# Splitting of the merge-gate weight chunks shared between Pool and Vector, and the second merge gate and first LRU splits moved into the cut-batch loop

A Trainium2 kernel in raw Bass, reviewed for correctness before it was run.

## The reference

~~~python
import math
import jax, jax.numpy as jnp
from jax import lax
import numpy as np
D_MODEL = 2048
BATCH = 1
SEQ = 512
DEPTH = 1
CHUNK = 64
Q_BLOCK = 128
N_HEADS = 16
Q_LORA = 512
KV_LORA = 512
QK_NOPE = 128
QK_ROPE = 64
V_HEAD = 128
MLA_WIDTH = N_HEADS * V_HEAD
ROPE_THETA = 10000.0
LRU_WIDTH = D_MODEL
LRU_BLOCKS = 16
LRU_BLOCK_DIM = LRU_WIDTH // LRU_BLOCKS
CONV_K = 4
LRU_C = 8.0
PLE_DIM = 256
EPS = 1e-6
IN_SIZES = (Q_LORA, KV_LORA, QK_ROPE, MLA_WIDTH, LRU_WIDTH, LRU_WIDTH, D_MODEL, D_MODEL)
IN_TOTAL = sum(IN_SIZES)
IN_SPLITS = tuple(int(s) for s in np.cumsum(IN_SIZES)[:-1])
kernel_name = "hybrid_mla_rglru_gated_merge"
def rms_norm(x, g):
    xf = x.astype(jnp.float32)
    y = xf * lax.rsqrt(jnp.mean(xf * xf, axis=-1, keepdims=True) + EPS)
    return (y * g.astype(jnp.float32)).astype(x.dtype)
def rope_tables(positions):
    inv_freq = ROPE_THETA ** (-jnp.arange(0, QK_ROPE, 2, dtype=jnp.float32) / QK_ROPE)
    ang = positions.astype(jnp.float32)[..., None] * inv_freq
    return jnp.cos(ang), jnp.sin(ang)
def apply_rope(x, cos, sin):
    x1, x2 = jnp.split(x, 2, axis=-1)
    c = cos.astype(x.dtype)
    s = sin.astype(x.dtype)
    return jnp.concatenate([x1 * c - x2 * s, x2 * c + x1 * s], axis=-1)
def mla_branch(q_lat, kv_lat, k_rope_raw, gate, cos, sin, q_a_norm, w_q_b, kv_a_norm, w_kv_b, w_o):
    B, S, _ = q_lat.shape
    q = (rms_norm(q_lat, q_a_norm) @ w_q_b).reshape(B, S, N_HEADS, QK_NOPE + QK_ROPE)
    q_nope, q_rope = q[..., :QK_NOPE], q[..., QK_NOPE:]
    q_rope = apply_rope(q_rope, cos[:, :, None, :], sin[:, :, None, :])
    kv = (rms_norm(kv_lat, kv_a_norm) @ w_kv_b).reshape(B, S, N_HEADS, QK_NOPE + V_HEAD)
    k_nope, v = kv[..., :QK_NOPE], kv[..., QK_NOPE:]
    k_rope = apply_rope(k_rope_raw, cos, sin)
    scale = 1.0 / math.sqrt(QK_NOPE + QK_ROPE)
    n_blk = S // Q_BLOCK
    k_chunk = jnp.arange(S) // CHUNK
    qn_b = q_nope.reshape(B, n_blk, Q_BLOCK, N_HEADS, QK_NOPE).transpose(1, 0, 2, 3, 4)
    qr_b = q_rope.reshape(B, n_blk, Q_BLOCK, N_HEADS, QK_ROPE).transpose(1, 0, 2, 3, 4)
    def attend(args):
        qn, qr, blk = args
        s = (jnp.einsum('bqhd,bkhd->bhqk', qn, k_nope)
             + jnp.einsum('bqhr,bkr->bhqk', qr, k_rope)).astype(jnp.float32) * scale
        q_chunk = (blk * Q_BLOCK + jnp.arange(Q_BLOCK)) // CHUNK
        mask = k_chunk[None, :] <= q_chunk[:, None]
        s = jnp.where(mask[None, None], s, -jnp.inf)
        pr = jax.nn.softmax(s, axis=-1).astype(v.dtype)
        return jnp.einsum('bhqk,bkhd->bqhd', pr, v)
    o = lax.map(attend, (qn_b, qr_b, jnp.arange(n_blk)))
    o = o.transpose(1, 0, 2, 3, 4).reshape(B, S, MLA_WIDTH)
    return (o * jax.nn.silu(gate)) @ w_o
def causal_dwconv(x, w, b):
    S = x.shape[1]
    xp = jnp.pad(x, ((0, 0), (CONV_K - 1, 0), (0, 0)))
    y = xp[:, 0:S, :] * w[0]
    for k in range(1, CONV_K):
        y = y + xp[:, k:k + S, :] * w[k]
    return y + b
def rglru_branch(u, gate, conv_w, conv_b, w_rg, b_rg, w_ig, b_ig, lam, w_o):
    B, S, _ = u.shape
    xc = causal_dwconv(u, conv_w, conv_b)
    xh = xc.reshape(B, S, LRU_BLOCKS, LRU_BLOCK_DIM)
    r = jax.nn.sigmoid(jnp.einsum('bshi,hij->bshj', xh, w_rg).reshape(B, S, LRU_WIDTH) + b_rg)
    i = jax.nn.sigmoid(jnp.einsum('bshi,hij->bshj', xh, w_ig).reshape(B, S, LRU_WIDTH) + b_ig)
    log_a = (-LRU_C * r.astype(jnp.float32)) * jax.nn.softplus(-lam.astype(jnp.float32))
    a = jnp.exp(log_a)
    mult = jnp.sqrt(-jnp.expm1(2.0 * log_a))
    bterm = mult * (i * xc).astype(jnp.float32)
    def combine(lhs, rhs):
        a1, b1 = lhs
        a2, b2 = rhs
        return a1 * a2, a2 * b1 + b2
    _, h = lax.associative_scan(combine, (a, bterm), axis=1)
    h = h.astype(u.dtype)
    return (h * jax.nn.silu(gate)) @ w_o
def setup_inputs(seed: int = 0) -> dict:
    key = jax.random.key(seed)
    ks = jax.random.split(key, 32)
    f32 = jnp.float32
    def nrm(k, shape, fan_in):
        return jax.random.normal(k, shape, f32) * (fan_in ** -0.5)
    def gain(k, shape):
        return 1.0 + 0.02 * jax.random.normal(k, shape, f32)
    x = jax.random.normal(ks[0], (BATCH, SEQ, D_MODEL), f32)
    p = jax.random.normal(ks[1], (DEPTH, BATCH, SEQ, PLE_DIM), f32)
    offset = jax.random.randint(ks[2], (BATCH, 1), 0, 4096, dtype=jnp.int32)
    positions = offset + jnp.arange(SEQ, dtype=jnp.int32)[None, :]
    u = jax.random.uniform(ks[3], (DEPTH, LRU_WIDTH), f32, 0.9, 0.999)
    a0 = u ** (1.0 / LRU_C)
    lru_lambda = jnp.log(a0) - jnp.log1p(-a0)
    return {
        "x": x,
        "p": p,
        "positions": positions,
        "attn_norm": gain(ks[4], (DEPTH, D_MODEL)),
        "w_in": nrm(ks[5], (DEPTH, D_MODEL, IN_TOTAL), D_MODEL),
        "q_a_norm": gain(ks[6], (DEPTH, Q_LORA)),
        "w_q_b": nrm(ks[7], (DEPTH, Q_LORA, N_HEADS * (QK_NOPE + QK_ROPE)), Q_LORA),
        "kv_a_norm": gain(ks[8], (DEPTH, KV_LORA)),
        "w_kv_b": nrm(ks[9], (DEPTH, KV_LORA, N_HEADS * (QK_NOPE + V_HEAD)), KV_LORA),
        "conv_w": nrm(ks[10], (DEPTH, CONV_K, LRU_WIDTH), CONV_K),
        "conv_b": 0.01 * jax.random.normal(ks[11], (DEPTH, LRU_WIDTH), f32),
        "w_rg": nrm(ks[12], (DEPTH, LRU_BLOCKS, LRU_BLOCK_DIM, LRU_BLOCK_DIM), LRU_BLOCK_DIM),
        "b_rg": 0.01 * jax.random.normal(ks[13], (DEPTH, LRU_WIDTH), f32),
        "w_ig": nrm(ks[14], (DEPTH, LRU_BLOCKS, LRU_BLOCK_DIM, LRU_BLOCK_DIM), LRU_BLOCK_DIM),
        "b_ig": 0.01 * jax.random.normal(ks[15], (DEPTH, LRU_WIDTH), f32),
        "lru_lambda": lru_lambda,
        "w_o_mla": nrm(ks[16], (DEPTH, MLA_WIDTH, D_MODEL), MLA_WIDTH),
        "w_o_lru": nrm(ks[17], (DEPTH, LRU_WIDTH, D_MODEL), LRU_WIDTH),
        "w_out": nrm(ks[18], (DEPTH, D_MODEL, D_MODEL), D_MODEL),
        "ple_norm": gain(ks[19], (DEPTH, D_MODEL)),
        "w_ple_gate": nrm(ks[20], (DEPTH, D_MODEL, D_MODEL), D_MODEL),
        "w_ple": nrm(ks[21], (DEPTH, PLE_DIM, D_MODEL), PLE_DIM),
        "final_norm": gain(ks[22], (D_MODEL,)),
    }
def reference(x, p, positions, attn_norm, w_in, q_a_norm, w_q_b, kv_a_norm, w_kv_b,
              conv_w, conv_b, w_rg, b_rg, w_ig, b_ig, lru_lambda,
              w_o_mla, w_o_lru, w_out, ple_norm, w_ple_gate, w_ple, final_norm):
    cos, sin = rope_tables(positions)
    for l in range(DEPTH):
        h = rms_norm(x, attn_norm[l])
        z = h @ w_in[l]
        q_lat, kv_lat, k_rope_raw, g_mla, u_lru, g_lru, m_mla, m_lru = jnp.split(z, IN_SPLITS, axis=-1)
        y_mla = mla_branch(q_lat, kv_lat, k_rope_raw, g_mla, cos, sin,
                           q_a_norm[l], w_q_b[l], kv_a_norm[l], w_kv_b[l], w_o_mla[l])
        y_lru = rglru_branch(u_lru, g_lru, conv_w[l], conv_b[l], w_rg[l], b_rg[l],
                             w_ig[l], b_ig[l], lru_lambda[l], w_o_lru[l])
        merged = jax.nn.sigmoid(m_mla) * y_mla + jax.nn.sigmoid(m_lru) * y_lru
        x = x + merged @ w_out[l]
        ple_gate = jax.nn.sigmoid(rms_norm(x, ple_norm[l]) @ w_ple_gate[l])
        x = x + (p[l] @ w_ple[l]) * ple_gate
    return rms_norm(x, final_norm)
_drawn_inputs = setup_inputs
def setup_inputs(seed=0):
    import zlib
    import numpy as np
    out = dict(_drawn_inputs(seed))
    spreads = {}
    factors = {'attn_norm': 8.0,
     'q_a_norm': 8.0,
     'kv_a_norm': 8.0,
     'conv_b': 15.438,
     'b_rg': 64.0,
     'b_ig': 64.0,
     'ple_norm': 64.0,
     'final_norm': 7.988,
     'p': 3.193,
     'w_ple_gate': 4.781,
     'w_ple': 3.193}
    for name, (base, spread) in spreads.items():
        noise = np.random.default_rng([zlib.crc32(name.encode()), seed]).standard_normal(out[name].shape)
        drawn = base * np.exp(spread * noise) if base else spread * noise
        out[name] = __import__('jax').numpy.asarray(drawn.astype(out[name].dtype))
    for name, factor in factors.items():
        out[name] = (out[name] * factor).astype(out[name].dtype)
    return out
~~~

## The kernel before

This version passed the check below.

Parts that the change does not touch are left out, as marked.

~~~python
from contextlib import ExitStack
import numpy as np
import concourse.bass as bass
from concourse import mybir
F32 = mybir.dt.float32
F32R = mybir.dt.float32r
I32 = mybir.dt.int32
ALU = mybir.AluOpType
ACT = mybir.ActivationFunctionType
AX_X = mybir.AxisListType.X
P = 128
EPS = 1e-6
LRU_C = 8.0
CHUNK = 64
QK_NOPE = 128
QK_ROPE = 64
V_HEAD = 128
ROPE_THETA = 10000.0
NEG = -2.0 ** 100
class Chain:
    def __init__(self, eng, sem):
        self.eng, self.sem, self.n = eng, sem, 0
# ... lines 23 to 34 left out
def trunk_layer(nc, x, p, positions, vectors, conv_w, w_in, w_q_b, w_kv_b, w_rg, w_ig, w_o_mla, w_o_lru,
                w_out, w_ple_gate, w_ple, final_norm, rope_const, out):
    S, D = x.shape
    PLE = p.shape[1]
    LORA = w_q_b.shape[0]
    HEADS = w_q_b.shape[1] // (QK_NOPE + QK_ROPE)
    TT = S // P
    KD = D // P
    KL = LORA // P
    KP = PLE // P
    W = 512
    NG = D // W
    RING = 4
    RAWC = 4
    SCALE = 1.0 / float(np.sqrt(QK_NOPE + QK_ROPE))
    assert S == W and TT == 4 and KD == 16 and KL == 4 and HEADS == 16 and NG == 4 and KP == 2
    COL_Q, COL_KV, COL_KR = 0, LORA, 2 * LORA
    COL_GMLA = COL_KR + QK_ROPE
    COL_U = COL_GMLA + D
    COL_GLRU = COL_U + D
    COL_M = COL_GLRU + D
    C_PLE = 0
    C_M = C_PLE + NG * KP
    C_LRU = C_M + 2 * KD
    C_M2 = C_LRU + 2 * NG * KD
    C_LAT = C_M2 + KD
    C_M3 = C_LAT + 2 * KD
    C_QR = (C_M3 + 2 * RAWC, C_M3 + 4 * RAWC)
    C_ATT = C_M3 + KD + 2 * KL
    C_Y = C_ATT + NG * 3 * KL
    C_O = C_Y + 2 * NG * KD
    C_E = C_O + NG * KD
    C_END = C_E + NG * KD
    U_M = (5, 4)
    U_SEVEN = (6, 5)
    U_LRU = (14, 13)
    U_M2 = 25
    U_LAT = (18, 26)
    U_M3 = 20
    U_QR = 28
    U_ATT = (21, 30)
    U_Y = (31, 40)
    U_O = (35, 44)
    UNITS, BATCHES = 4 * NG, 16 * NG
    H = S // 2
    LAG = 4
    V_ATTN, V_PLE, V_CB, V_BRG, V_BIG, V_LAM = (KD * n for n in range(6))
    V_QA, V_KVA = 6 * KD, 6 * KD + KL
    N1 = 6 * KD + 2 * KL
    V_CW = N1
    N2 = 4 * KD
    ple_scr = nc.dram_tensor("ple_scr", [NG, P, TT, W], F32).ap()
    sig_scr = nc.dram_tensor("sig_scr", [2 * NG, P, 4, S], F32).ap()
    gate_scr = nc.dram_tensor("gate_scr", [NG, P, 4, S], F32).ap()
    lru_scr = nc.dram_tensor("lru_scr", [NG, P, 4, S], F32).ap()
    o_scr = nc.dram_tensor("o_scr", [NG, P, 4, S], F32).ap()
    with ExitStack() as ctx:
        def sb(name, shape, dt=F32):
            return ctx.enter_context(nc.sbuf_tensor(name, shape, dt))
        def sem(name):
            return ctx.enter_context(nc.semaphore(name))
        def lay(*tensors):
            with ExitStack() as place:
                return [place.enter_context(nc.sbuf_tensor(n, s, d)) for n, s, d in tensors]
        sb("line_pad", [P, 96])
        with ExitStack() as place:
            wblock = [place.enter_context(nc.sbuf_tensor(f"wblock{n}", [P, 4, 2 * P], F32)) for n in range(3)]
            tw1 = place.enter_context(nc.sbuf_tensor("tw1", [P, 4, 2, P], F32))
            cut2 = place.enter_context(nc.sbuf_tensor("cut2", [P, 2, 7, 2, P], F32R))
# ... lines 104 to 165 left out
        ps = ctx.enter_context(nc.psum_tensor("ps", [P, 8, 512], F32))
# ... lines 167 to 197 left out
        X_SET = (0, 1, 0, 1)
# ... lines 199 to 201 left out
        PRODUCTS = (W11, W21, T2, T3, T1, T4, W22)
# ... lines 203 to 210 left out
        TURN = {0: (0, 0, 0), 1: (1, 0, 4 * P), 3: (1, 3 * P, 7 * P), 2: (2, 0, 8 * P)}
        TURN_BANKS = ((0, 0, 4 * P), (1, 4 * P, 4 * P), (2, 8 * P, 2 * P))
# ... lines 213 to 222 left out
        def _(sp):
            sp.dma_start(praw[:], p.rearrange("(t q) n -> q t n", q=P)).then_inc(p_landed, 16)
            def slot_free(r, i=0, stride=0):
                if r >= 2:
                    sp.wait_ge(lo_ready, i * (stride * RAWC) + (r - 1) * RAWC)
            def block_rows(w, col, j):
                return w[j * RAWC * P:(j + 1) * RAWC * P, bass.ds(col, W)].rearrange("(k q) n -> q k n", q=P)
            def load_x(t):
                sp.dma_start(xraw[:, t], x[t * P:(t + 1) * P, :]).then_inc(x_landed[t], 16)
            for r in range(2):
# ... lines 233 to 235 left out
                for k in range(KP):
                    sp.dma_start(raw[:, r].rearrange("q (c k) n -> q k c n", k=KP)[:, k],
                                 w_ple[k * P:(k + 1) * P, 2 * r * W:2 * (r + 1) * W].rearrange("q (c n) -> q c n", n=W)
                                 ).then_inc(raw_landed[r], 16)
            def two_groups(c0, i, sources):
                for g, (w, col) in enumerate(sources):
                    for j in range(4):
                        r = c0 // RAWC + 4 * g + j
                        slot_free(r, i, 8)
                        sp.dma_start(raw[:, r % 2], block_rows(w, col, j)).then_inc(raw_landed[r % 2], 16)
            two_groups(C_M, 0, ((w_in, COL_M), (w_in, COL_M + W)))
            for n in range(BATCHES):
                u, j = n // 4, n % 4
                col = COL_M + 2 * W + 2 * P * u if u < UNITS // 2 else COL_GMLA + 2 * P * (u - UNITS // 2)
                if n < 3:
                    sp.wait_ge(lo_ready, C_LRU - RAWC if n < 2 else C_LRU)
                else:
                    sp.wait_ge(cut_lo, n - 2)
                    sp.wait_ge(cut_lo_part, n - 2)
                for slot, (e, f) in enumerate(((0, 0), (1, 0), (1, 1), (0, 1))):
                    sp.dma_start(quarters(n)[:, slot], w_in[4 * j * P:4 * (j + 1) * P, col + f * P:col + (f + 1) * P].rearrange(
                        "(k e q) n -> q e k n", q=P, e=2)[:, e]).then_inc(block_landed[n % 3], 16)
            sp.wait_ge(cut_lo, BATCHES)
            with sp.Fori(0, NG) as i:
                two_groups(C_LRU, i, ((w_in, i * W + COL_U), (w_in, i * W + COL_GLRU)))
            m2 = COL_M + 2 * (NG - 1) * W
            two_groups(C_M2, 0, ((w_in, m2), (w_in, COL_Q)))
# ... lines 263 to 265 left out
            for n, (what, j) in enumerate((("m", 0), ("m", 1), ("qr", 0), ("m", 2), ("qr", 1), ("m", 3))):
                r = C_M3 // RAWC + n
                slot_free(r)
                if what == "m":
                    sp.dma_start(raw[:, r % 2], block_rows(w_in, m2 + W, j)).then_inc(raw_landed[r % 2], 16)
                else:
                    for k in range(KL):
                        sp.dma_start(raw[:, r % 2, k].rearrange("q (h d) -> q h d", d=QK_ROPE),
                                     wq[:, k, 8 * j:8 * j + 8, QK_NOPE:]).then_inc(raw_landed[r % 2], 16)
            with sp.Fori(0, NG // 2) as i:
                for b in range(2):
                    for part, (w, d0) in enumerate(((wq, 0), (wkv, 0), (wkv, QK_NOPE))):
                        r = C_ATT // RAWC + 3 * b + part
                        slot_free(r, i, 6)
                        for k in range(KL):
                            sp.dma_start(raw[:, r % 2, k].rearrange("q (h d) -> q h d", d=P),
                                         w[:, k, bass.ds(i * 8 + 4 * b, 4), d0:d0 + P]).then_inc(raw_landed[r % 2], 16)
            r = C_Y // RAWC
            slot_free(r)
            sp.sem_inc(raw_landed[r % 2], 16 * (KL - 1))
            with sp.Fori(0, NG) as i:
                two_groups(C_Y, i, ((w_o_lru, i * W), (w_o_mla, i * W)))
            with sp.Fori(0, NG // 2) as i:
                two_groups(C_O, i, ((w_out, i * (2 * W)), (w_out, i * (2 * W) + W)))
            with sp.Fori(0, NG // 2) as i:
                two_groups(C_E, i, ((w_ple_gate, i * (2 * W)), (w_ple_gate, i * (2 * W) + W)))
            for t in range(TT):
                sp.wait_ge(out_ready[t], 2)
                sp.dma_start(out[t * P:(t + 1) * P, :], x1[:, t]).then_inc(out_stored, 16)
            sp.wait_ge(out_stored, 16 * TT)
        @block.gpsimd
        def _(pool):
            pool.memset(ident[:], 0.0).then_inc(consts_ready, 1)
            pool.memset(ones[:], 1.0).then_inc(consts_ready, 1)
            pool.memset(maskl[:].bitcast(F32), 0.0).then_inc(consts_ready, 1)
            pool.memset(maskr[:].bitcast(F32), 0.0).then_inc(consts_ready, 1)
            pool.wait_ge(consts_ready, 4)
            pool.affine_select(out=ident[:], in_=ident[:], compare_op=ALU.not_equal, fill=1.0, base=0,
                               pattern=[[-1, P]], channel_multiplier=1).then_inc(consts_ready, 1)
            pool.memset(maskl[0:1, 0:CHUNK].bitcast(F32), 1.0).then_inc(consts_ready, 1)
            pool.memset(maskr[0:1, CHUNK:P].bitcast(F32), NEG).then_inc(consts_ready, 1)
            def low_parts(c0, i):
                for k in range(2 * RAWC):
                    pool.wait_ge(hi_ready, i * (2 * RAWC) + (c0 + k + 1))
                    pool.tensor_tensor(wlo[:, k % RING], raw[:, k // RAWC, k % RAWC],
                                       whi[:, k % RING].bitcast(F32), ALU.subtract).then_inc(lo_ready, 1)
            low_parts(C_PLE, 0)
            with pool.Fori(0, (C_END - C_LRU) // (2 * RAWC)) as i:
                low_parts(C_LRU, i)
        @block.scalar
        def _(act):
            step = Chain(act, act_step)
            def split(c, i=0, stride=0):
                if c >= C_END:
                    return
                if c % RAWC == 0:
                    act.wait_ge(raw_landed[c // RAWC % 2], landed(c, i, stride))
                if c >= RING:
                    act.wait_ge(chunk_used, i * stride + (c - RING + 1))
                act.activation(whi[:, c % RING], raw[:, c // RAWC % 2, c % RAWC], ACT.Copy).then_inc(hi_ready, 1)
            act.dma_start(vrow[0:N1, 0, :], vectors).then_inc(vec_landed, 16)
            act.dma_start(vrow[0:N2, 1, :], conv_w.rearrange("k (j q) -> (k j) q", q=P)).then_inc(vec_landed, 16)
            act.dma_start(ropec[:], rope_const).then_inc(vec_landed, 16)
            act.wait_ge(turned, 1)
            for k in range(KP):
                act.activation(pthi[:, k], ps[:, k], ACT.Copy).then_inc(pt_hi, 1)
            for c in range(RING):
                split(c)
            def square_x(t):
                act.wait_ge(x_landed[t], 16)
                act.activation(sqj[:, t], xraw[:, t], ACT.Square, accum_out=ssq[:, 0, t:t + 1]).then_inc(sumsq_ready, 1)
            def root_x():
                act.wait_ge(root_asked, TT)
                act.activation(nrm[:, 0, 2], nrm[:, 0, 1], ACT.Sqrt).then_inc(root_ready, TT)
            def scale_x(t):
                act.activation(xraw[:, t], xraw[:, t], ACT.Copy, scale=nrm[:, 0, 3, t:t + 1]).then_inc(xs_ready, 1)
            def ple_store(g):
                act.wait_ge(released[(g + 1) % 2], (1, 2, 2, 5)[g])
                act.dma_start(ple_scr[g], ple_stage(g)).then_inc(stage_stored, 16)
            def ple_out(g):
                s = (g + 1) % 2
                act.wait_ge(chunk_used, (g + 1) * KP)
                for m in range(TT):
                    ins = act.activation(ple_stage(g)[:, m], ps[:, 4 * s + m], ACT.Copy)
                ins.then_inc(released[s], 1)
                ple_store(g)
            def x_turned(n):
                for k in range(4 * n, 4 * n + 4):
                    act.wait_ge(turned, 3 + k)
                    act.activation(hhi[:, k], ps[:, 4 * X_SET[n] + k % 4], ACT.Copy,
                                   scale=vec[:, V_ATTN + k:V_ATTN + k + 1]).then_inc(h_hi, 1)
            for t in range(TT):
                square_x(t)
            split(RING)
            split(RING + 1)
            root_x()
            ple_store(0)
            act.wait_ge(x_rstd, 1)
            scale_x(2)
            scale_x(3)
            ple_store(1)
            split(RING + 2)
            split(RING + 3)
            act.wait_ge(vec_ready, 1)
            x_turned(0)
            ple_store(2)
            x_turned(1)
            split(C_M)
            x_turned(2)
            split(C_M + 1)
            x_turned(3)
            split(C_M + 2)
            ple_out(3)
            split(C_M + 3)
            for g in range(2):
                s = (g + 1) % 2
                for k in range(KD):
                    if g == 0 or k < KD - RING:
                        split(C_M + RING + g * KD + k)
                    n = g * KD + k - LAG
                    if n >= 0 and n % 2 == 0 and n < 16:
                        at = (slice(None), n // 4, slice(4 * (n // 2 % 2), 4 * (n // 2 % 2) + 4))
                        act.wait_ge(s_whole, n // 2 + 1)
                        act.activation(shi[at], swhole[at], ACT.Copy).then_inc(s_hi, 1)
                act.wait_ge(chunk_used, C_M + (g + 1) * KD)
                act.wait_ge(stage_stored, 16 * (NG + g))
                for m in range(4):
                    ins = act.activation(stage[:, m], ps[:, 4 * s + m], ACT.Sigmoid)
                ins.then_inc(released[s], 1)
                act.wait_ge(released[s], U_M[s] + 1)
                act.dma_start(sig_scr[g], stage[:]).then_inc(stage_stored, 16)
            def copy_first(u):
                act.wait_ge(cut_used, 4 * (u + 1))
                if u == 0:
                    act.wait_ge(stage_stored, 16 * (NG + 2))
                if u > UNITS // 2:
                    act.wait_ge(z_done, u - UNITS // 2)
                act.activation(z[:, 7], ps[:, 4 * ((u + 1) % 2), 0:H], ACT.Copy).then_inc(z_first, 1)
            def sigmoid_unit(u):
                act.wait_ge(z_ready, u + 1)
                act.sem_inc(released[(u + 1) % 2], 1)
                gate = u >= UNITS // 2
                act.activation(z[:, 4:8] if gate else z[:, 0:4], z[:, 0:4], ACT.Sigmoid).then_inc(z_gate, 1)
            def store_unit(u):
                if u >= UNITS // 2:
                    act.wait_ge(z_done, u - UNITS // 2 + 1)
                else:
                    act.wait_ge(z_gate, u + 1)
                scr, g = unit_group(u)
                act.dma_start(scr[g][:, 2 * (u % 2):2 * (u % 2) + 2], stage[:, 0:2]).then_inc(z_stored, 16)
            for n in range(BATCHES + 5):
                if n < BATCHES:
                    cut = cuts[n % 3]
                    if n == 0:
                        act.wait_ge(s_lo, 16)
                    if n == 2:
                        act.wait_ge(chunk_used, C_LRU)
                    if n >= 3:
                        act.wait_ge(cut_used, n - 2)
                    act.wait_ge(block_landed[n % 3], 64 * (n // 3 + 1))
                    act.activation(cut[:, 0, W11:T1], quarters(n)[:, 0:3], ACT.Copy).then_inc(cut_whi, 1)
                if n >= 6 and n % 4 == 2:
                    copy_first(n // 4 - 1)
                if n < BATCHES:
                    act.wait_ge(sums_ready, n + 1)
                    act.activation(cut[:, 0, T1:], tws[n % 2][:], ACT.Copy).then_inc(cut_thi, 1)
                if n >= 7 and n % 4 == 3:
                    sigmoid_unit(n // 4 - 1)
                if n >= 8 and n % 4 == 0:
                    store_unit(n // 4 - 2)
            act.wait_ge(cut_used, BATCHES)
            for j, w in enumerate((w_rg, w_ig)):
                act.dma_start(graw[:, :, j * P:(j + 1) * P], w.rearrange("h i j -> i h j")).then_inc(graw_landed, 16)
            for c in range(C_LRU, C_LRU + RING):
                split(c)
            act.wait_ge(sp_exp_asked, 1)
            act.activation(spt[:, 1], spt[:, 0], ACT.Exp, scale=-1.0).then_inc(sp_exp_ready, 1)
            act.wait_ge(z_stored, 16 * UNITS)
            def lru_finish(k, i):
                if k == 0:
                    act.wait_ge(ri_ready, i * 8 + 8)
                    for t in range(4):
                        act.activation(upad[:, t, 3:], rr[:, t], ACT.Tanh,
                                       scale=sp8[:, bass.ds(i * 4 + t, 1)]).then_inc(decay_ready, 1)
                if k == 1:
                    act.wait_ge(decay_ready, i * 8 + 4)
                    for t in range(4):
                        act.activation(rr[:, t], rr[:, t], ACT.Exp,
                                       scale=nsp8[:, bass.ds(i * 4 + t, 1)]).then_inc(decay_ready, 1)
                if k == 4:
                    for t in range(4):
                        act.wait_ge(var_ready, i * 4 + (t + 1))
                        act.activation(upad[:, t, 3:], upad[:, t, 3:], ACT.Sqrt).then_inc(mult_ready, 1)
                if k == 6:
                    act.wait_ge(stage_stored, i * 16 + 16 * (NG + 2))
                    for m in range(4):
                        act.activation(gg[:, m], ps[:, m], ACT.Sigmoid).then_inc(lgate_ready, 1)
                if k == 12:
                    act.wait_ge(lru_ready, i + 1)
                    act.dma_start(lru_scr[bass.ds(i, 1)].rearrange("a q m n -> q (a m) n"), gg[:]).then_inc(stage_stored, 16)
            def lru_input(i, n):
                for k in range(KD):
                    split(C_LRU + n * 2 * KD + RING + k, i, 2 * KD)
                    if n:
                        lru_finish(k, i)
                    if k == 8:
                        act.activation(gwhi[:], graw[:, bass.ds(i * 4 + 4 * n, 4)], ACT.Copy).then_inc(gw_hi, 1)
            def lru_gates(i, n):
                for k in range(KD):
                    split(C_LRU + n * 2 * KD + RING + KD + k, i, 2 * KD)
                    if k in (2, 4, 6, 7):
                        t = (2, 4, 6, 7).index(k)
                        act.wait_ge(xc_ready, i * 4 + (4 * n + t + 1))
                        act.activation(xchi[:, t], xc[:, t], ACT.Copy).then_inc(xc_hi, 1)
                    if k in (8, 9, 11, 12):
                        t = (8, 9, 11, 12).index(k)
                        b = 4 + 2 * (t % 2)
                        act.wait_ge(gates_done, i * 4 + (4 * n + t + 1))
                        act.activation(rr[:, t], ps[:, b], ACT.Sigmoid,
                                       bias=vec[:, bass.ds(i * 4 + (V_BRG + 4 * n + t), 1)]).then_inc(ri_ready, 1)
                        act.activation(ii[:, t], ps[:, b + 1], ACT.Sigmoid,
                                       bias=vec[:, bass.ds(i * 4 + (V_BIG + 4 * n + t), 1)]).then_inc(ri_ready, 1)
                        if t % 2:
                            act.wait_ge(ri_ready, i * 8 + (8 * n + 2 * t + 2))
                            act.sem_inc(released[1], 1)
            act.wait_ge(graw_landed, 32)
            act.wait_ge(sp_ready, 1)
# ... lines 493 to 511 left out
            def rope_out(s, dst):
                for t in range(4):
                    step(act.activation(dst[:, t], ps[:, 4 * s + t], ACT.Copy))
                act.sem_inc(released[s], 1)
                act.sem_inc(rope_raw, 1)
            def squares(lat, n):
                if n == 0:
                    act.wait_ge(sig_stored, 16)
                for m in range(KL):
                    act.wait_ge(lat_raw, n + m + 1)
                    act.activation(stage[:, m], lat[:, m], ACT.Square).then_inc(lat_square, 1)
            def merge_gate_out(n, s, used, stored):
                for m in range(4):
                    ins = act.activation(stage[:, m], ps[:, 4 * s + m], ACT.Sigmoid)
                ins.then_inc(released[s], 1)
                act.wait_ge(released[s], used + 1)
                act.dma_start(sig_scr[2 * (NG - 1) + n], stage[:]).then_inc(stored, 16)
            for k in range(KD):
                split(C_M2 + RING + k)
# ... lines 531 to 581 left out
            with act.Fori(0, NG // 2) as i:
# ... lines 583 to 586 left out
                for b in range(2):
                    ks, pt = b, 1 - b
                    for part in range(b, 3):
                        for k in range(KL):
                            split(C_ATT + RING + 12 * b + part * KL + k, i, 24)
                        if part == 2:
                            act.wait_ge(stage_idle, i * 32 + 16 * (b + 1))
                            act.dma_start(stage[:], gate_scr[bass.ds(i * 2 + b, 1)].rearrange("a q m n -> q (a m) n")).then_inc(gate_landed, 16)
                            if b:
                                act.dma_start(llo[:, bass.ds(i * 8, 8)].bitcast(F32),
# ... lines 597 to 641 left out
                    act.wait_ge(o_out, i * 8 + (4 * b + 4))
                    act.dma_start(o_scr[bass.ds(i * 2 + b, 1)].rearrange("a q m n -> q (a m) n"), stage[:]).then_inc(stage_idle, 16)
            act.wait_ge(stage_idle, 16 * (NG + 1))
            for g in range(NG):
                act.dma_start(olo[:, 4 * g:4 * g + 4].bitcast(F32), o_scr[g]).then_inc(o_landed[g], 16)
            with act.Fori(0, NG) as i:
                for g in range(2):
                    for k in range(KD):
                        split(C_Y + RING + g * KD + k, i, 2 * KD)
                        if k == 2:
                            act.wait_ge(y_out, i * 2 + (g + 1))
                            act.dma_start(stage[:], sig_scr[bass.ds(i + (1 - g) * NG, 1)].rearrange("a q m n -> q (a m) n")).then_inc(sig_landed, 16)
            def x1_turned(g):
                for kk in range(4):
                    act.wait_ge(x1t_done, 4 * g + kk + 1)
                    k = 4 * g + kk
                    act.activation(x1hi[:, k], ps[:, 4 * ((g + 1) % 2) + kk], ACT.Copy,
                                   scale=vec[:, V_PLE + k:V_PLE + k + 1]).then_inc(x1_hi, 1)
            act.wait_ge(chunk_used, C_O)
            for t in range(TT):
                act.dma_start(x1[:, t], x[t * P:(t + 1) * P, :]).then_inc(xr_landed, 16)
# ... lines 663 to 676 left out
            for g in range(NG):
# ... lines 678 to 685 left out
                if g == NG - 1:
                    break
                act.wait_ge(chunk_used, C_E + (g + 1) * KD)
                act.wait_ge(rstd1_ready, 1)
                for t in range(TT):
# ... lines 691 to 697 left out
            def last_gate(t):
                act.wait_ge(last_done, t + 1)
                act.wait_ge(x2_ready, TT * (NG - 2) + t + 1)
                act.activation(stage[:, t], ps[:, t], ACT.Sigmoid, scale=nrm[:, 1, 3, t:t + 1]).then_inc(egate_ready, 1)
            def last_square(t):
                act.wait_ge(x2_ready, TT * (NG - 1) + t + 1)
# ... lines 704 to 719 left out
        def _(dve):
# ... lines 721 to 723 left out
            def lo_of(out_, whole, hi):
                return dve.tensor_tensor(out_, whole, hi.bitcast(F32), ALU.subtract)
            def newton(y, v, t):
                step(dve.tensor_tensor(t, y, y, ALU.mult))
# ... lines 728 to 744 left out
            step(dve.tensor_copy(vec[:, V_CW:V_CW + N2], ps[:, 3, 0:N2]))
            signal(released[0])
            signal(vec_ready)
            def ple_out(g):
                s = (g + 1) % 2
                dve.wait_ge(chunk_used, (g + 1) * KP)
                for m in range(TT):
                    ins = dve.tensor_copy(ple_stage(g)[:, m], ps[:, 4 * s + m])
                ins.then_inc(released[s], 1)
            ple_out(0)
            dve.wait_ge(sumsq_ready, TT)
# ... lines 756 to 764 left out
            for k in range(KD):
                s = X_SET[k // 4]
                dve.wait_ge(h_hi, k + 1)
                dve.scalar_tensor_tensor(hlo[:, k], ps[:, 4 * s + k % 4], vec[:, V_ATTN + k:V_ATTN + k + 1],
                                         hhi[:, k].bitcast(F32), ALU.mult, ALU.subtract).then_inc(h_lo, 1)
                if k % 4 == 3:
                    dve.wait_ge(h_lo, k + 1)
                    signal(released[s])
            def chunk_lo(c):
                dve.wait_ge(hi_ready, c + 1)
                dve.tensor_tensor(wlo[:, c % RING], raw[:, c // RAWC % 2, c % RAWC],
                                  whi[:, c % RING].bitcast(F32), ALU.subtract).then_inc(lo_ready, 1)
            def sum_piece(f, p):
                k = slice(4 * p, 4 * p + 4, 2)
                k2 = slice(4 * p + 1, 4 * p + 4, 2)
                at = swhole[:, :, 2 * p:2 * p + 2]
                one, two = slice(0, H), slice(H, S)
                first, second = (two, two) if f == 0 else (one, two)
                def part(t, kk, tok):
                    return t[:, kk, tok].bitcast(F32)
                if f % 2 == 0:
                    ka, kb = (k, k2) if f == 0 else (k, k)
                    step(dve.tensor_tensor(at[:, f], part(hhi, ka, first), part(hhi, kb, second), ALU.subtract))
                    step(dve.tensor_tensor(at[:, f], at[:, f], part(hlo, ka, first), ALU.add))
                    step(dve.tensor_tensor(at[:, f], at[:, f], part(hlo, kb, second), ALU.subtract))
                else:
                    kk, op = (k, ALU.subtract) if f == 1 else (k2, ALU.add)
                    step(dve.tensor_tensor(at[:, f], at[:, f - 1 if f == 1 else 1], part(hhi, kk, one), op))
                    step(dve.tensor_tensor(at[:, f], at[:, f], part(hlo, kk, one), op))
                if p % 2:
                    signal(s_whole)
            def sum_low(n):
                dve.wait_ge(s_hi, n // 2 + 1)
                at = (slice(None), n // 4, slice(2 * (n % 4), 2 * (n % 4) + 2))
                lo_of(slo[at], swhole[at], shi[at]).then_inc(s_lo, 1)
            dve.wait_ge(stage_stored, 16 * NG)
            for c in range(2 * KD):
                chunk_lo(C_M + c)
                if 3 <= c < 19:
                    sum_piece((c - 3) // 4, (c - 3) % 4)
                elif 19 <= c < 27:
                    sum_low(2 * (c - 19))
                    sum_low(2 * (c - 19) + 1)
            def sum_step(n, k):
                if n >= BATCHES:
                    return
                tw, w = tws[n % 2], quarters(n)
                if k == 0:
                    dve.wait_ge(block_landed[n % 3], 64 * (n // 3 + 1))
                    if n == 1:
                        dve.wait_ge(lo_ready, C_LRU)
                    if n >= 2:
                        dve.wait_ge(cut_lo, n - 1)
                    dve.tensor_tensor(tw[:, 0:2], w[:, 0:3:2], w[:, 3:4].broadcast_to([P, 2, 2, P]), ALU.add).then_inc(sum_part, 1)
                elif k == 1:
                    dve.wait_ge(sum_part, 2 * n + 1)
                    dve.tensor_tensor(tw[:, 2], tw[:, 1], w[:, 0], ALU.add).then_inc(sum_part, 1)
                else:
                    dve.wait_ge(sum_part, 2 * n + 2)
                    dve.tensor_tensor(tw[:, 3], tw[:, 2], w[:, 1], ALU.add).then_inc(sums_ready, 1)
            def low_step(n, k):
                if not 0 <= n < BATCHES:
                    return
                cut = cuts[n % 3]
                if k == 0:
                    dve.wait_ge(cut_whi, n + 1)
                    lo_of(cut[:, 1, W11:T1], quarters(n)[:, 0:3], cut[:, 0, W11:T1]).then_inc(cut_lo_part, 1)
                else:
                    dve.wait_ge(cut_thi, n + 1)
                    lo_of(cut[:, 1, T1:], tws[n % 2][:], cut[:, 0, T1:]).then_inc(cut_lo, 1)
            def combine(n, k):
# ... lines 836 to 848 left out
                elif k == 2:
                    dve.wait_ge(z_part, 3 * u + 2)
                    dve.tensor_tensor(z[:, 3:7:3], q[:, 4:5].broadcast_to([P, 2, H]), z[:, 4:6], ALU.subtract).then_inc(z_part, 1)
                else:
                    dve.wait_ge(z_part, 3 * u + 3)
                    dve.tensor_tensor(z[:, 1:3], z[:, 4:7:2], q[:, 5:7], ALU.add).then_inc(z_ready, 1)
            def gate(n):
                u = n // 4 - 2
                if n % 4 == 0 and u >= UNITS // 2:
                    dve.wait_ge(z_gate, u + 1)
                    dve.tensor_tensor(z[:, 0:4], z[:, 0:4], z[:, 4:8], ALU.mult).then_inc(z_done, 1)
            for n in range(BATCHES + 5):
                sum_step(n, 0)
                combine(n, 0)
# ... lines 863 to 888 left out
            with dve.Fori(0, NG) as i:
                step.enter(i, 49)
                dve.wait_ge(chunk_used, i * (2 * KD) + (C_LRU + KD))
                for m in range(4):
                    step(dve.tensor_copy(upad[:, m, 3:], ps[:, 4 + m]), wait=m == 3)
# ... lines 894 to 928 left out
            step.leave(NG)
            dve.wait_ge(stage_stored, 16 * (2 * NG + 2))
            dve.wait_ge(pos_landed, 16)
            MAGIC = 1.5 * 2.0 ** 23
# ... lines 933 to 935 left out
            HALF = float(np.nextafter(np.float32(np.pi), np.float32(0)))
# ... lines 937 to 950 left out
            def latent(c, bank0, lat, n):
                dve.wait_ge(chunk_used, c)
                for m in range(KL):
                    dve.tensor_copy(lat[:, m], ps[:, bank0 + m]).then_inc(lat_raw, 1)
# ... lines 955 to 1006 left out
            with dve.Fori(0, NG // 2) as i:
# ... lines 1008 to 1012 left out
                def projection_lo(b, part):
                    hi, lo = ((qnhi, qnlo), (knhi, knlo), (vhi, vlo))[part]
                    s = (part + b + 1) % 2
                    for m in range(4):
                        dve.wait_ge(proj_hi, i * 24 + (12 * b + 4 * part + m + 1))
                        step(dve.scalar_tensor_tensor(lo[:, m], ps[:, 4 * s + m], 1.0 if part else SCALE,
                                                      hi[:, m].bitcast(F32), ALU.mult, ALU.subtract), wait=m == 3)
                        if part == 2 and m == 1:
                            maximum(b, 0, 3)
                    signal(released[s])
                for b in range(2):
# ... lines 1024 to 1042 left out
                    def turned_lo(h, j):
                        bank, o, n = TURN_BANKS[j]
                        dve.wait_ge(pj_hi, i * 24 + (12 * b + 3 * h + (3 - j)))
                        dve.tensor_tensor(pjlo[:, o:o + n], ps[:, 4 * pt + bank, 0:n], pjhi[:, o:o + n].bitcast(F32),
                                          ALU.subtract).then_inc(pj_lo, 1)
                    def output(h):
                        dve.wait_ge(pv_done, i * 8 + (4 * b + h + 1))
                        if h == 0:
                            dve.wait_ge(gate_landed, i * 32 + 16 * (b + 1))
                        dve.tensor_tensor(stage[:, h], ps[:, 4 * pt + 3], stage[:, h], ALU.mult).then_inc(o_out, 1)
                    for h in range(5):
                        if 0 < h < 4:
# ... lines 1055 to 1086 left out
            def merge_lru(i):
                dve.wait_ge(chunk_used, i * (2 * KD) + (C_Y + KD))
                dve.wait_ge(sig_landed, i * 32 + 16)
                for m in range(4):
                    step(dve.tensor_tensor(merged[:, bass.ds(i * 4 + m, 1)].rearrange("q a n -> q (a n)"), ps[:, 4 + m], stage[:, m], ALU.mult), wait=m == 3)
                signal(released[1])
                signal(y_out)
            def merge_mla(i):
                dve.wait_ge(chunk_used, i * (2 * KD) + (C_Y + 2 * KD))
                dve.wait_ge(sig_landed, i * 32 + 32)
                for m in range(4):
                    step(dve.tensor_tensor(stage[:, m], ps[:, m], stage[:, m], ALU.mult), wait=m == 3)
                signal(released[0])
                for m in range(4):
                    at = merged[:, bass.ds(i * 4 + m, 1)].rearrange("q a n -> q (a n)")
                    step(dve.tensor_tensor(at, at, stage[:, m], ALU.add), wait=m == 3)
                signal(y_out)
            def split_merged(t):
# ... lines 1105 to 1126 left out
            for g in range(NG):
                dve.wait_ge(chunk_used, C_O + (g + 1) * KD)
                for t in range(TT):
                    at = x1[:, t, g * W:(g + 1) * W]
# ... lines 1131 to 1177 left out
        def _(pe):
# ... lines 1179 to 1196 left out
            def claim(s, n, i=0, per=0):
                if n:
                    pe.wait_ge(released[s], i * per + n)
            def chunk(c, what, s, ahi, alo, k, kn, i=0, stride=0):
                pe.wait_ge(lo_ready, i * stride + (c + 1))
                what(s, c % RING, ahi, alo, k == 0, k == kn - 1).then_inc(chunk_used, 1)
            use = [0, 0]
            def take(s):
# ... lines 1205 to 1250 left out
            for n in range(BATCHES):
# ... lines 1252 to 1257 left out
                for e in range(2):
                    k = 2 * j + e
                    for i, what in enumerate(PRODUCTS):
# ... lines 1261 to 1266 left out
                        ins = pe.matmul(o, l, ahi, start=False, stop=last, skip_group_check=True)
                ins.then_inc(cut_used, 1)
            with pe.Fori(0, NG) as i:
                def gates(t):
# ... lines 1271 to 1436 left out
            for t in range(TT):
                for k in range(KD - RING, KD):
                    if t == 0:
                        pe.wait_ge(lo_ready, C_END - KD + k + 1)
                    slot = (C_E + (NG - 1) * KD + k) % RING
                    h, l = x1hi[:, k, t * P:(t + 1) * P], x1lo[:, k, t * P:(t + 1) * P]
# ... lines 1443 to 1446 left out
def kernel(**inputs):
# ... lines 1448 to 1462 left out
    for name in names:
# ... lines 1464 to 1466 left out
        args.append(nc.dram_tensor("in_" + name, a.shape, mybir.dt.from_np(a.dtype), kind="ExternalInput").ap())
    arrays["in_rope_const"] = np.ascontiguousarray(rope_const)
    args.append(nc.dram_tensor("in_rope_const", rope_const.shape, F32, kind="ExternalInput").ap())
    shape = np.asarray(inputs["x"]).shape
    out = nc.dram_tensor("out", shape[1:], F32, kind="ExternalOutput").ap()
# ... lines 1472 to 1475 left out
~~~

## The change

The change shortens the stalls at both ends of the cut-batch phase. Pool takes over the low parts of the first RING merge-gate chunks, so TensorE can start them while Vector still waits for the PLE stores; Vector's wait moves to just before it first writes `swhole`. The second merge gate is evacuated at batch 2, so the first two cuts are prepared while TensorE finishes that group. The first four LRU chunks are split as soon as batch 62 has released the third cut buffer.

~~~diff
--- before.py
+++ after.py
@@ -309,8 +309,12 @@
                     pool.wait_ge(hi_ready, i * (2 * RAWC) + (c0 + k + 1))
                     pool.tensor_tensor(wlo[:, k % RING], raw[:, k // RAWC, k % RAWC],
                                        whi[:, k % RING].bitcast(F32), ALU.subtract).then_inc(lo_ready, 1)
             low_parts(C_PLE, 0)
+            for k in range(RING):
+                pool.wait_ge(hi_ready, C_M + k + 1)
+                pool.tensor_tensor(wlo[:, k % RING], raw[:, k // RAWC, k % RAWC],
+                                   whi[:, k % RING].bitcast(F32), ALU.subtract).then_inc(lo_ready, 1)
             with pool.Fori(0, (C_END - C_LRU) // (2 * RAWC)) as i:
                 low_parts(C_LRU, i)
         @block.scalar
         def _(act):
@@ -376,25 +380,28 @@
             x_turned(3)
             split(C_M + 2)
             ple_out(3)
             split(C_M + 3)
+            def merge_gate(g):
+                s = (g + 1) % 2
+                act.wait_ge(chunk_used, C_M + (g + 1) * KD)
+                act.wait_ge(stage_stored, 16 * (NG + g))
+                for m in range(4):
+                    ins = act.activation(stage[:, m], ps[:, 4 * s + m], ACT.Sigmoid)
+                ins.then_inc(released[s], 1)
+                act.wait_ge(released[s], U_M[s] + 1)
+                act.dma_start(sig_scr[g], stage[:]).then_inc(stage_stored, 16)
             for g in range(2):
-                s = (g + 1) % 2
                 for k in range(KD):
                     if g == 0 or k < KD - RING:
                         split(C_M + RING + g * KD + k)
                     n = g * KD + k - LAG
                     if n >= 0 and n % 2 == 0 and n < 16:
                         at = (slice(None), n // 4, slice(4 * (n // 2 % 2), 4 * (n // 2 % 2) + 4))
                         act.wait_ge(s_whole, n // 2 + 1)
                         act.activation(shi[at], swhole[at], ACT.Copy).then_inc(s_hi, 1)
-                act.wait_ge(chunk_used, C_M + (g + 1) * KD)
-                act.wait_ge(stage_stored, 16 * (NG + g))
-                for m in range(4):
-                    ins = act.activation(stage[:, m], ps[:, 4 * s + m], ACT.Sigmoid)
-                ins.then_inc(released[s], 1)
-                act.wait_ge(released[s], U_M[s] + 1)
-                act.dma_start(sig_scr[g], stage[:]).then_inc(stage_stored, 16)
+                if g == 0:
+                    merge_gate(0)
             def copy_first(u):
                 act.wait_ge(cut_used, 4 * (u + 1))
                 if u == 0:
                     act.wait_ge(stage_stored, 16 * (NG + 2))
@@ -418,13 +425,17 @@
                     cut = cuts[n % 3]
                     if n == 0:
                         act.wait_ge(s_lo, 16)
                     if n == 2:
-                        act.wait_ge(chunk_used, C_LRU)
+                        merge_gate(1)
                     if n >= 3:
                         act.wait_ge(cut_used, n - 2)
                     act.wait_ge(block_landed[n % 3], 64 * (n // 3 + 1))
                     act.activation(cut[:, 0, W11:T1], quarters(n)[:, 0:3], ACT.Copy).then_inc(cut_whi, 1)
+                if n == BATCHES:
+                    act.wait_ge(cut_used, BATCHES - 1)
+                    for c in range(C_LRU, C_LRU + RING):
+                        split(c)
                 if n >= 6 and n % 4 == 2:
                     copy_first(n // 4 - 1)
                 if n < BATCHES:
                     act.wait_ge(sums_ready, n + 1)
@@ -435,10 +446,8 @@
                     store_unit(n // 4 - 2)
             act.wait_ge(cut_used, BATCHES)
             for j, w in enumerate((w_rg, w_ig)):
                 act.dma_start(graw[:, :, j * P:(j + 1) * P], w.rearrange("h i j -> i h j")).then_inc(graw_landed, 16)
-            for c in range(C_LRU, C_LRU + RING):
-                split(c)
             act.wait_ge(sp_exp_asked, 1)
             act.activation(spt[:, 1], spt[:, 0], ACT.Exp, scale=-1.0).then_inc(sp_exp_ready, 1)
             act.wait_ge(z_stored, 16 * UNITS)
             def lru_finish(k, i):
@@ -796,11 +805,13 @@
             def sum_low(n):
                 dve.wait_ge(s_hi, n // 2 + 1)
                 at = (slice(None), n // 4, slice(2 * (n % 4), 2 * (n % 4) + 2))
                 lo_of(slo[at], swhole[at], shi[at]).then_inc(s_lo, 1)
-            dve.wait_ge(stage_stored, 16 * NG)
             for c in range(2 * KD):
-                chunk_lo(C_M + c)
+                if c == 3:
+                    dve.wait_ge(stage_stored, 16 * NG)
+                if c >= RING:
+                    chunk_lo(C_M + c)
                 if 3 <= c < 19:
                     sum_piece((c - 3) // 4, (c - 3) % 4)
                 elif 19 <= c < 27:
                     sum_low(2 * (c - 19))
~~~

## The check

The check is the build for the chip, then a run in the instruction-level simulator with its race detector on. The run must end, and the outputs must be finite and agree with the reference within bounds. The ways it can end:

A. it passes
B. a data race: two accesses to the same memory (SBUF, PSUM or DRAM) that nothing orders, a PSUM bank conflict among them
C. a semaphore race: a wait that different increments can meet, or an increment or clear that is not ordered with a wait and can change what the wait sees
D. deadlock or hang: instructions wait on each other for ever, whether the build finds the cycle, the simulator stops, or the run times out
E. NaN or inf turns up in an output or on the way
F. wrong values: finite, but they differ from the reference by more than the check allows
G. a read of memory that was never written or still holds another tile's data, or an access out of bounds
H. the build refuses the kernel: no space, an operand or instruction that the hardware rules do not allow, or a check of the builder such as low-precision accumulation
I. the chip stops the program with an error

## The review, before the run

Constants: C_M = 8, C_LRU = 40, RING = RAWC = 4, BATCHES = 64.

**`lo_ready`, total.** Pool does chunks 0–7 and now 8–11. Vector does 12–39 (`if c >= RING: chunk_lo(C_M + c)`), and Pool resumes at 40. The total stays 40 before C_LRU. Slots also agree: chunk 8+k uses `raw[:, 0, k]` and ring slot k.

**`lo_ready`, order of the incrementers.** This deserves the least trust. The semaphore is a plain count, and TensorE reads it as "chunk c is ready" through `pe.wait_ge(lo_ready, i * stride + (c + 1))`. That holds only if increments arrive in chunk order across engines.

- Old hand-over, Pool to Vector at chunk 8: `dve.wait_ge(stage_stored, 16 * NG)` came first. Store 3 is issued by `ple_out(3)` after `chunk_used >= 8`, and TensorE had then waited for `lo_ready >= 8`. All Pool increments were therefore in.
- New hand-over, at chunk 12: the same wait sits at c == 3 and still proves only chunks 0–7.
- Vector's `chunk_lo(12)` waits for `hi_ready >= 13`. ScalarE's `split(12)` waits for `chunk_used >= 9`, hence `lo_ready >= 9`, so only Pool's chunk 8 is proved.
- Raw slot r = 3, which holds chunk 12, waits only for `lo_ready >= 8`.

Nothing visible makes Pool finish 9, 10 and 11 before Vector increments for 12. With the count at 9, TensorE's wait for 10 can be met by Pool's chunk 9 or by Vector's chunk 12. In the second case `wlo[:, 1]` is read before it is written. SP's `slot_free(4)`, which waits for 12, could likewise reload `raw[:, 0]` under Pool's read of chunk 11.

Ordinary timing favours Pool, because Vector also waits for a store and runs a `sum_piece`. That is timing, not an edge. An order-based detector should object to the semaphore itself.

**Vector to Pool at chunk 40.** Pool waits for `hi_ready >= 41`. `split(40)` follows `merge_gate(1)`, which waits for `chunk_used >= 8 + 32 = 40`. This one is ordered.

**`wlo` ring reuse.** Pool's chunk 8+k follows `hi_ready`, which follows `chunk_used >= 5 + k`. Safe.

**`swhole`.** The store wait still precedes the first `sum_piece`, at c == 3. Safe.

**`merge_gate(1)` at n == 2.** Its `chunk_used` wait of 40 equals the removed wait for C_LRU, so `cut2` stays guarded. `stage` is next written by `copy_first(0)` at n == 6, behind `stage_stored >= 16 * (NG + 2)`. It reads banks 0–3, while unit 0 uses 4–7. `released[0]` reaches 6, matching U_SEVEN.

**Cuts 0 and 1.** They are now written before `chunk_used` reaches 40. The layout is left out, but two 14 KiB cuts and one 4 KiB `tw` make exactly the 32 KiB of `swhole`, and the `s_lo >= 16` wait fits that overlay. `cut2` had its own wait, so it is probably the only cut over the weight ring.

**Early LRU splits.** The last user of `cut2` is batch 62 (62 % 3 == 2). `cut_used >= 63` covers it, and batch 63 uses cut 0. SP reloads `raw` only after `cut_lo >= 64`.

**Deadlock.** All splits through 39 are issued before n = 0, so `merge_gate(1)` can finish. At n = 64, the `cut_thi` increment that SP's chain needs was issued at n = 63. No cycle found.

**Numerics, shapes, build.** The arithmetic is the same subtraction and the same sigmoids on the same operands. The Pool operands are all in SBUF.

Chances: A 0.16, B 0.08, C 0.68, D 0.03, E 0.01, F 0.02, G 0.01, H 0.01, I 0.00.

Forecast: C

## The result

The version failed with a semaphore race.

~~~text
SemaphoreRace: DVE (I-3524) increments semaphore 123:lo_ready from 12 to 13 and is not ordered after PE (I-6471)'s wait for it >= 10, which can be met by Pool (I-972) (incremented it to 10) and also by this update: on hardware the wait may pass after either.
~~~

## The repair

A later version passed the same check. Against the failing version:

~~~diff
--- before.py
+++ after.py
@@ -803,18 +803,20 @@
                 if p % 2:
                     signal(s_whole)
             def sum_low(n):
                 dve.wait_ge(s_hi, n // 2 + 1)
                 at = (slice(None), n // 4, slice(2 * (n % 4), 2 * (n % 4) + 2))
                 lo_of(slo[at], swhole[at], shi[at]).then_inc(s_lo, 1)
             for c in range(2 * KD):
                 if c == 3:
                     dve.wait_ge(stage_stored, 16 * NG)
+                if c == RING:
+                    dve.wait_ge(lo_ready, C_M + RING)
                 if c >= RING:
                     chunk_lo(C_M + c)
                 if 3 <= c < 19:
                     sum_piece((c - 3) // 4, (c - 3) % 4)
                 elif 19 <= c < 27:
                     sum_low(2 * (c - 19))
                     sum_low(2 * (c - 19) + 1)
             def sum_step(n, k):
                 if n >= BATCHES:
~~~

## Why

**The fault.** `lo_ready` is one plain count raised by two engines. TensorE reads it as a statement about a particular chunk: `pe.wait_ge(lo_ready, i * stride + (c + 1))`. That reading holds only if increments arrive in chunk order.

With C_M = 8 and RING = 4, Pool now raises the count for chunks 8–11 in its new loop. Vector starts at chunk 12 through `if c >= RING:` and `chunk_lo(C_M + c)`. Nothing orders Vector's first increment behind Pool's last three.

- `chunk_lo(12)` waits for `hi_ready >= 13`, which needs ScalarE's `split(12)`.
- `split(12)` waits for `chunk_used >= 12 - 4 + 1 = 9`, so TensorE has finished chunk 8 and its wait for `lo_ready >= 9` has passed. This proves Pool's chunk 8 and no later one.
- `dve.wait_ge(stage_stored, 16 * NG)`, now at `c == 3`, needs the fourth PLE store. That store follows `act.wait_ge(chunk_used, (g + 1) * KP)` with g = 3, so it proves only chunks 0–7.

**The message.** The wait for `>= 10` is TensorE's wait for chunk 9. Pool's increment to 10 is chunk 9, the one meant. Vector's increment from 12 to 13 is its first, for chunk 12. In the simulated run Pool happened to finish all four first, so the count stood at 12. The detector judges the orders that are allowed, not the one that ran. With the count at 9, Vector's chunk 12 could raise it to 10 and release TensorE before Pool had written chunk 9. The wait for 10 is the first that can be affected, because the wait for 9 is ordered by the `chunk_used` chain above.

**Why the earlier version passed.** Vector took over at chunk 8, and the store wait stood before the whole loop. That wait carried, through `chunk_used >= 8`, the proof that Pool's chunks 0–7 were in. The change moved the hand-over by four chunks, while the store wait still proved only chunks 0–7.

**The repair.** Its only added lines are `if c == RING:` and `dve.wait_ge(lo_ready, C_M + RING)`. Before this point Vector has raised `lo_ready` not once, so 12 can be reached only by Pool's twelve increments, for chunks 0–11. Every Vector increment then comes after these twelve. No wait for 12 or less can be met by Vector, and the waits for 13 to 40 count Vector's own chunks in order; Pool's next increment, for chunk 40, was already ordered behind them.

This cures the fault and does not merely silence the check, because it adds the missing edge between the two incrementers. It also covers `slot_free` for the reload of `raw[:, 0]`, whose wait is for `lo_ready >= 12`. Before the repair, Vector could have filled that count while Pool still had chunk 11 to read.

The wait adds no cycle: Pool's chunks 8–11 need only `hi_ready` up to 12, and nothing Vector does from c == 4 on feeds that.

**Not involved.** `merge_gate`, its call at `n == 2`, the early LRU splits at `n == BATCHES` and the store wait at `c == 3` stand unchanged in the version that passed.

**Not settled.** No run shows Vector really overtaking Pool. Parts of TensorE's program are left out, so its use of `chunk` for each group is read from the definition and from the message.

## On a chip

Yes, if Vector finished chunk 12 before Pool finished chunk 9: TensorE could multiply with `wlo[:, 1]` still holding, in whole or in part, the low part of chunk 5, and the gate could come out finite but wrong; this rests on the code, and harm on a chip was not run. The Trainium skill's "SBUF — State Buffer" says that a Vector instruction with two SBUF inputs and a Pool instruction that reads SBUF exclude each other on a shared port, so `sum_piece` can hold Pool back. How often Vector would win is not shown.

## The review in hindsight

The review named the fault, its place and its letter. The deciding step was to ask what the moved store wait still proves: "New hand-over, at chunk 12: the same wait sits at c == 3 and still proves only chunks 0–7." It then followed `chunk_lo(12)` through `hi_ready`, `split(12)` and `chunk_used >= 9`, and found that only Pool's chunk 8 is covered.

Its example, a wait for 10 met "by Pool's chunk 9 or by Vector's chunk 12", is the pair of updates in the tool's message. It did not stop at the totals, which agree at 40, and it set aside the likely timing with "That is timing, not an edge."

Its clearances of `merge_gate(1)` at `n == 2`, of `swhole`, of the cuts and of the early LRU splits are consistent with the repaired version, which leaves all of them as they were and passes.

## What to carry to other kernels

When work that raises one counting semaphore is divided anew between two engines and a consumer reads the count as "item c is ready", matching totals are not enough: find the edge that puts the second engine's first increment behind the first engine's last. A wait that used to give this edge by a detour stops giving it once the hand-over moves past what it proves. Where a consumer reads the count as "item c is ready", check whether the second engine waits for the hand-over value on that same semaphore before its first increment, and whether the first engine's increments alone can bring the count to that value. A run in which the engines happened to finish in the right order does not show that the order is enforced.
